# RWKV pair step: full-width per-head products in PSUM, with matching strided evacuations

A Trainium2 kernel in raw Bass, reviewed for correctness before it was run.

## The reference

~~~python
import jax
import jax.numpy as jnp
from jax import lax
import numpy as np
D_MODEL = 2048
BATCH = 1
SEQ = 256
DEPTH = 2
PLE_DIM = 256
EPS = 1e-6
RW_HEAD_DIM = 64
RW_WIDTH = D_MODEL // 4
RW_HEADS = RW_WIDTH // RW_HEAD_DIM
RW_DECAY_RANK = 32
RW_AAA_RANK = 32
RW_GATE_RANK = 96
RW_LN_EPS = 64e-5
RW_COLS = 3 * RW_WIDTH + RW_DECAY_RANK + RW_AAA_RANK + RW_GATE_RANK
GD_HEAD_DIM = 128
GD_WIDTH = 3 * D_MODEL // 8
GD_HEADS = GD_WIDTH // GD_HEAD_DIM
GD_CONV = 5
GD_CHUNK = 64
GD_COLS = 4 * GD_WIDTH + 4 * GD_HEADS
ML_V_DIM = 128
ML_QK_DIM = 64
ML_WIDTH = D_MODEL - RW_WIDTH - GD_WIDTH
ML_HEADS = ML_WIDTH // ML_V_DIM
ML_CHUNK = 64
ML_GATE_CAP = 15.0
ML_COLS = 2 * ML_HEADS * ML_QK_DIM + 2 * ML_WIDTH + 4 * ML_HEADS
N_IN = RW_COLS + GD_COLS + ML_COLS
D_FF = 11 * D_MODEL // 4
FFN_CONV = 3
kernel_name = "hybrid_rwkv7_gdn_mlstm_encoder"
def _rms_norm(x, g):
    xf = x.astype(jnp.float32)
    y = xf * lax.rsqrt(jnp.mean(xf * xf, axis=-1, keepdims=True) + EPS)
    return (y * g.astype(jnp.float32)).astype(x.dtype)
def _l2_normalize(x):
    xf = x.astype(jnp.float32)
    return xf * lax.rsqrt(jnp.sum(xf * xf, axis=-1, keepdims=True) + 1e-6)
def _softcap(x):
    return ML_GATE_CAP * jnp.tanh(x / ML_GATE_CAP)
def _dwconv_centred(x, w):
    K, C = w.shape
    return lax.conv_general_dilated(
        x, w[:, None, :].astype(x.dtype), window_strides=(1,),
        padding=[(K // 2, K // 2)], dimension_numbers=("NWC", "WIO", "NWC"),
        feature_group_count=C)
def _token_shift_bidir(z, mu):
    prev = jnp.pad(z[:, :-1], ((0, 0), (1, 0), (0, 0)))
    nxt = jnp.pad(z[:, 1:], ((0, 0), (0, 1), (0, 0)))
    return z + mu[0] * (prev - z) + mu[1] * (nxt - z)
def _heads_first(x):
    return jnp.swapaxes(x, 1, 2)
def _dir_stack_shared(x):
    return jnp.stack([x, jnp.flip(x, axis=2)])
def _dir_stack_gate(g):
    g = jnp.transpose(g, (2, 0, 3, 1))
    return jnp.stack([g[0], jnp.flip(g[1], axis=-1)])
def _dir_merge(y):
    return jnp.swapaxes(y[0] + jnp.flip(y[1], axis=2), 1, 2)
def _rw_time_major(fwd, bwd):
    B, T = fwd.shape[:2]
    s = jnp.stack([fwd, jnp.flip(bwd, axis=1)])
    return jnp.moveaxis(s, 2, 0).reshape(T, 2, B, RW_HEADS, RW_HEAD_DIM)
def _rwkv7_mix(z, mu, w0, w2, a0, a2, g2, k_k, k_a, r_k, ln_g, ln_b):
    B, T, _ = z.shape
    z = _token_shift_bidir(z, mu).astype(jnp.float32)
    W = RW_WIDTH
    r, k, v, zw, za, zg = jnp.split(
        z, [W, 2 * W, 3 * W, 3 * W + RW_DECAY_RANK, 3 * W + RW_DECAY_RANK + RW_AAA_RANK], axis=-1)
    w_log = -jax.nn.softplus(-(w0 + jnp.einsum("btr,drc->btdc", jnp.tanh(zw), w2))) - 0.5
    decay = jnp.exp(-jnp.exp(w_log))
    a = jax.nn.sigmoid(a0 + jnp.einsum("btr,drc->btdc", za, a2))
    g = jax.nn.sigmoid(zg) @ g2
    kk = _l2_normalize((k * k_k).reshape(B, T, RW_HEADS, RW_HEAD_DIM)).reshape(B, T, W)
    kd = k[:, :, None, :] * (1.0 + (a - 1.0) * k_a)
    bvec = kk[:, :, None, :] * a
    xs = (_rw_time_major(r, r), _rw_time_major(decay[:, :, 0], decay[:, :, 1]),
          _rw_time_major(kd[:, :, 0], kd[:, :, 1]), _rw_time_major(v, v),
          _rw_time_major(-kk, -kk), _rw_time_major(bvec[:, :, 0], bvec[:, :, 1]))
    def step(S, inp):
        r_t, w_t, k_t, v_t, a_t, b_t = inp
        sa = jnp.einsum("dbhij,dbhj->dbhi", S, a_t)
        S = S * w_t[..., None, :] + sa[..., :, None] * b_t[..., None, :] + v_t[..., :, None] * k_t[..., None, :]
        return S, jnp.einsum("dbhij,dbhj->dbhi", S, r_t)
    S0 = jnp.zeros((2, B, RW_HEADS, RW_HEAD_DIM, RW_HEAD_DIM), jnp.float32)
    _, ys = lax.scan(step, S0, xs)
    y = jnp.moveaxis(ys[:, 0] + jnp.flip(ys[:, 1], axis=0), 0, 1)
    mean = jnp.mean(y, axis=-1, keepdims=True)
    var = jnp.mean(jnp.square(y - mean), axis=-1, keepdims=True)
    y = ((y - mean) * lax.rsqrt(var + RW_LN_EPS)).reshape(B, T, W) * ln_g + ln_b
    coef = jnp.sum(r.reshape(B, T, 1, RW_HEADS, RW_HEAD_DIM) * kd.reshape(B, T, 2, RW_HEADS, RW_HEAD_DIM) * r_k,
                   axis=(2, 4))
    bonus = (coef[..., None] * v.reshape(B, T, RW_HEADS, RW_HEAD_DIM)).reshape(B, T, W)
    return (y + bonus) * g
def _chunk_gated_delta(q, k, v, g, beta):
    *lead, T, dk = q.shape
    dv = v.shape[-1]
    C = GD_CHUNK
    n = T // C
    q = q.reshape(*lead, n, C, dk)
    k = k.reshape(*lead, n, C, dk)
    v = v.reshape(*lead, n, C, dv)
    g = jnp.cumsum(g.reshape(*lead, n, C), axis=-1)
    beta = beta.reshape(*lead, n, C)
    incl = jnp.tril(jnp.ones((C, C), dtype=bool))
    strict = jnp.tril(jnp.ones((C, C), dtype=bool), -1)
    diff = g[..., :, None] - g[..., None, :]
    decay = jnp.where(incl, jnp.exp(jnp.where(incl, diff, 0.0)), 0.0)
    kb = k * beta[..., None]
    L = jnp.where(strict, jnp.einsum("...id,...jd->...ij", kb, k) * decay, 0.0)
    eye = jnp.eye(C, dtype=q.dtype)
    rhs = jnp.concatenate([v * beta[..., None], kb * jnp.exp(g)[..., None]], axis=-1)
    sol = lax.linalg.triangular_solve(eye + L, rhs, left_side=True, lower=True, unit_diagonal=True)
    u, w = sol[..., :dv], sol[..., dv:]
    intra = jnp.where(incl, jnp.einsum("...id,...jd->...ij", q, k) * decay, 0.0)
    front = lambda a: jnp.moveaxis(a, len(lead), 0)
    def step(S, inp):
        q_c, k_c, u_c, w_c, g_c, a_c = inp
        v_new = u_c - jnp.einsum("...cd,...de->...ce", w_c, S)
        o = jnp.einsum("...cd,...de->...ce", q_c * jnp.exp(g_c)[..., None], S) + a_c @ v_new
        g_last = g_c[..., -1:]
        k_w = k_c * jnp.exp(g_last - g_c)[..., None]
        S = S * jnp.exp(g_last)[..., None] + jnp.einsum("...cd,...ce->...de", k_w, v_new)
        return S, o
    S0 = jnp.zeros((*lead, dk, dv), jnp.float32)
    _, o = lax.scan(step, S0, (front(q), front(k), front(u), front(w), front(g), front(intra)))
    return jnp.moveaxis(o, 0, len(lead)).reshape(*lead, T, dv)
def _gated_deltanet_mix(z, conv_w, a_log, dt_bias, norm_g):
    B, T, _ = z.shape
    qkv, zgate, za, zb = jnp.split(z, [3 * GD_WIDTH, 4 * GD_WIDTH, 4 * GD_WIDTH + 2 * GD_HEADS], axis=-1)
    qkv = jax.nn.silu(_dwconv_centred(qkv, conv_w)).astype(jnp.float32)
    q, k, v = jnp.split(qkv, 3, axis=-1)
    q = _l2_normalize(q.reshape(B, T, GD_HEADS, GD_HEAD_DIM)) * GD_HEAD_DIM ** -0.5
    k = _l2_normalize(k.reshape(B, T, GD_HEADS, GD_HEAD_DIM))
    v = v.reshape(B, T, GD_HEADS, GD_HEAD_DIM)
    za = za.astype(jnp.float32).reshape(B, T, 2, GD_HEADS)
    g = -jnp.exp(a_log) * jax.nn.softplus(za + dt_bias)
    beta = jax.nn.sigmoid(zb.astype(jnp.float32).reshape(B, T, 2, GD_HEADS))
    o = _chunk_gated_delta(_dir_stack_shared(_heads_first(q)), _dir_stack_shared(_heads_first(k)),
                           _dir_stack_shared(_heads_first(v)), _dir_stack_gate(g), _dir_stack_gate(beta))
    o = _dir_merge(o)
    o = _rms_norm(o, norm_g) * jax.nn.silu(zgate.astype(jnp.float32).reshape(B, T, GD_HEADS, GD_HEAD_DIM))
    return o.reshape(B, T, GD_WIDTH)
def _mlstm_chunked(q, k, v, ig, lf):
    *lead, T, dk = q.shape
    dv = v.shape[-1]
    C = ML_CHUNK
    n = T // C
    q = q.reshape(*lead, n, C, dk)
    k = k.reshape(*lead, n, C, dk)
    v = v.reshape(*lead, n, C, dv)
    ig = ig.reshape(*lead, n, C)
    b = jnp.cumsum(lf.reshape(*lead, n, C), axis=-1)
    incl = jnp.tril(jnp.ones((C, C), dtype=bool))
    front = lambda a: jnp.moveaxis(a, len(lead), 0)
    def step(carry, inp):
        c_mat, n_vec, m = carry
        q_c, k_c, v_c, i_c, b_c = inp
        log_w = jnp.where(incl, b_c[..., :, None] - b_c[..., None, :] + i_c[..., None, :], -jnp.inf)
        log_prev = b_c + m[..., None]
        m_t = jnp.maximum(log_prev, jnp.max(log_w, axis=-1))
        prev_scale = jnp.exp(log_prev - m_t)
        w = jnp.exp(log_w - m_t[..., None]) * jnp.einsum("...td,...sd->...ts", q_c, k_c)
        num = prev_scale[..., None] * jnp.einsum("...td,...de->...te", q_c, c_mat) + w @ v_c
        den = prev_scale * jnp.einsum("...td,...d->...t", q_c, n_vec) + jnp.sum(w, axis=-1)
        h = num / jnp.maximum(jnp.abs(den), jnp.exp(-m_t))[..., None]
        log_end = b_c[..., -1:] - b_c + i_c
        m_new = jnp.maximum(b_c[..., -1] + m, jnp.max(log_end, axis=-1))
        decay_prev = jnp.exp(b_c[..., -1] + m - m_new)
        k_w = k_c * jnp.exp(log_end - m_new[..., None])[..., None]
        c_mat = decay_prev[..., None, None] * c_mat + jnp.einsum("...sd,...se->...de", k_w, v_c)
        n_vec = decay_prev[..., None] * n_vec + jnp.sum(k_w, axis=-2)
        return (c_mat, n_vec, m_new), h
    init = (jnp.zeros((*lead, dk, dv), jnp.float32), jnp.zeros((*lead, dk), jnp.float32),
            jnp.zeros(tuple(lead), jnp.float32))
    _, h = lax.scan(step, init, (front(q), front(k), front(v), front(ig), front(b)))
    return jnp.moveaxis(h, 0, len(lead)).reshape(*lead, T, dv)
def _mlstm_mix(z, i_bias, f_bias, norm_g):
    B, T, _ = z.shape
    qk = ML_HEADS * ML_QK_DIM
    q, k, v, o, zi, zf = jnp.split(
        z.astype(jnp.float32),
        [qk, 2 * qk, 2 * qk + ML_WIDTH, 2 * qk + 2 * ML_WIDTH, 2 * qk + 2 * ML_WIDTH + 2 * ML_HEADS], axis=-1)
    q = _heads_first(q.reshape(B, T, ML_HEADS, ML_QK_DIM))
    k = _heads_first(k.reshape(B, T, ML_HEADS, ML_QK_DIM)) * ML_QK_DIM ** -0.5
    v = _heads_first(v.reshape(B, T, ML_HEADS, ML_V_DIM))
    ig = _softcap(zi.reshape(B, T, 2, ML_HEADS) + i_bias)
    lf = jax.nn.log_sigmoid(_softcap(zf.reshape(B, T, 2, ML_HEADS) + f_bias))
    h = _mlstm_chunked(_dir_stack_shared(q), _dir_stack_shared(k), _dir_stack_shared(v),
                       _dir_stack_gate(ig), _dir_stack_gate(lf))
    h = _dir_merge(h)
    h = _rms_norm(h, norm_g.reshape(ML_HEADS, ML_V_DIM)) * jax.nn.sigmoid(o.reshape(B, T, ML_HEADS, ML_V_DIM))
    return h.reshape(B, T, ML_WIDTH)
def setup_inputs(seed: int = 0) -> dict:
    key = jax.random.key(seed)
    ks = jax.random.split(key, 32)
    nrm = lambda i, shape: jax.random.normal(ks[i], shape, jnp.float32)
    uni = lambda i, shape, lo, hi: jax.random.uniform(ks[i], shape, jnp.float32, lo, hi)
    L, D = DEPTH, D_MODEL
    return {
        "x": nrm(0, (BATCH, SEQ, D)),
        "p": nrm(1, (L, BATCH, SEQ, PLE_DIM)),
        "norm_mix": 1.0 + 0.02 * nrm(2, (L, D)),
        "w_in": nrm(3, (L, D, N_IN)) * D ** -0.5,
        "rw_shift_mu": uni(4, (L, 2, RW_COLS), 0.0, 0.5),
        "rw_w0": uni(5, (L, 2, RW_WIDTH), -4.0, 1.0),
        "rw_w2": nrm(6, (L, 2, RW_DECAY_RANK, RW_WIDTH)) * RW_DECAY_RANK ** -0.5,
        "rw_a0": 0.1 * nrm(7, (L, 2, RW_WIDTH)),
        "rw_a2": nrm(8, (L, 2, RW_AAA_RANK, RW_WIDTH)) * RW_AAA_RANK ** -0.5,
        "rw_g2": nrm(9, (L, RW_GATE_RANK, RW_WIDTH)) * RW_GATE_RANK ** -0.5,
        "rw_k_k": 0.85 + 0.02 * nrm(10, (L, RW_WIDTH)),
        "rw_k_a": 1.0 + 0.02 * nrm(11, (L, RW_WIDTH)),
        "rw_r_k": 0.1 * nrm(12, (L, RW_HEADS, RW_HEAD_DIM)),
        "rw_ln_g": 1.0 + 0.02 * nrm(13, (L, RW_WIDTH)),
        "rw_ln_b": 0.02 * nrm(14, (L, RW_WIDTH)),
        "gd_conv_w": nrm(15, (L, GD_CONV, 3 * GD_WIDTH)) * GD_CONV ** -0.5,
        "gd_a_log": jnp.log(uni(16, (L, 2, GD_HEADS), 1.0, 16.0)),
        "gd_dt_bias": uni(17, (L, 2, GD_HEADS), -4.6, -2.3),
        "gd_norm_g": 1.0 + 0.02 * nrm(18, (L, GD_HEAD_DIM)),
        "ml_i_bias": 0.1 * nrm(19, (L, 2, ML_HEADS)),
        "ml_f_bias": uni(20, (L, 2, ML_HEADS), 3.0, 6.0),
        "ml_norm_g": 1.0 + 0.02 * nrm(21, (L, ML_WIDTH)),
        "w_out": nrm(22, (L, D, D)) * D ** -0.5,
        "norm_ffn": 1.0 + 0.02 * nrm(23, (L, D)),
        "w_up": nrm(24, (L, D, 2 * D_FF)) * D ** -0.5,
        "ffn_conv_w": nrm(25, (L, FFN_CONV, 2 * D_FF)) * FFN_CONV ** -0.5,
        "ffn_conv_b": 0.02 * nrm(26, (L, 2 * D_FF)),
        "w_down": nrm(27, (L, D_FF, D)) * D_FF ** -0.5,
        "norm_ple": 1.0 + 0.02 * nrm(28, (L, D)),
        "w_ple_gate": nrm(29, (L, D, D)) * D ** -0.5,
        "w_ple_proj": nrm(30, (L, PLE_DIM, D)) * PLE_DIM ** -0.5,
        "norm_final": 1.0 + 0.02 * nrm(31, (D,)),
    }
def reference(x, p, norm_mix, w_in, rw_shift_mu, rw_w0, rw_w2, rw_a0, rw_a2, rw_g2, rw_k_k, rw_k_a,
              rw_r_k, rw_ln_g, rw_ln_b, gd_conv_w, gd_a_log, gd_dt_bias, gd_norm_g, ml_i_bias, ml_f_bias,
              ml_norm_g, w_out, norm_ffn, w_up, ffn_conv_w, ffn_conv_b, w_down, norm_ple, w_ple_gate,
              w_ple_proj, norm_final):
    h = x
    for i in range(DEPTH):
        u = _rms_norm(h, norm_mix[i])
        z = u @ w_in[i]
        z_rw, z_gd, z_ml = jnp.split(z, [RW_COLS, RW_COLS + GD_COLS], axis=-1)
        y_rw = _rwkv7_mix(z_rw, rw_shift_mu[i], rw_w0[i], rw_w2[i], rw_a0[i], rw_a2[i], rw_g2[i],
                          rw_k_k[i], rw_k_a[i], rw_r_k[i], rw_ln_g[i], rw_ln_b[i])
        y_gd = _gated_deltanet_mix(z_gd, gd_conv_w[i], gd_a_log[i], gd_dt_bias[i], gd_norm_g[i])
        y_ml = _mlstm_mix(z_ml, ml_i_bias[i], ml_f_bias[i], ml_norm_g[i])
        y = jnp.concatenate([y_rw, y_gd, y_ml], axis=-1).astype(h.dtype)
        h = h + y @ w_out[i]
        u = _rms_norm(h, norm_ffn[i])
        up = _dwconv_centred(u @ w_up[i], ffn_conv_w[i]) + ffn_conv_b[i]
        gate, val = jnp.split(up, 2, axis=-1)
        h = h + (jax.nn.silu(gate) * val) @ w_down[i]
        u = _rms_norm(h, norm_ple[i])
        h = h + jax.nn.sigmoid(u @ w_ple_gate[i]) * (p[i] @ w_ple_proj[i])
    return _rms_norm(h, norm_final)
_drawn_inputs = setup_inputs
def setup_inputs(seed=0):
    import zlib
    import numpy as np
    out = dict(_drawn_inputs(seed))
    spreads = {}
    factors = {'rw_a0': 3.849,
     'rw_k_k': 8.0,
     'rw_k_a': 6.556,
     'rw_ln_g': 7.572,
     'rw_ln_b': 6.572,
     'gd_norm_g': 5.737,
     'ml_i_bias': 8.0,
     'ml_norm_g': 6.421,
     'norm_ffn': 2.924,
     'ffn_conv_b': 2.965,
     'norm_ple': 8.0,
     'norm_final': 2.881}
    for name, (base, spread) in spreads.items():
        noise = np.random.default_rng([zlib.crc32(name.encode()), seed]).standard_normal(out[name].shape)
        drawn = base * np.exp(spread * noise) if base else spread * noise
        out[name] = jnp.asarray(drawn.astype(out[name].dtype))
    for name, factor in factors.items():
        out[name] = (out[name] * factor).astype(out[name].dtype)
    return out
~~~

## The kernel before

This version passed the check below.

Parts that the change does not touch are left out, as marked.

~~~python
from contextlib import ExitStack
import math
import concourse.bass as bass
from concourse import mybir
from concourse.bass import ds
F32 = mybir.dt.float32
F32R = mybir.dt.float32r
BF16 = mybir.dt.bfloat16
I16 = mybir.dt.int16
ALU = mybir.AluOpType
ACT = mybir.ActivationFunctionType
AX_X = mybir.AxisListType.X
P = 128
EPS = 1e-6
RW_LN_EPS = 64e-5
ML_GATE_CAP = 15.0
KAPPA = math.exp(-0.5)
def trunk(nc, x, p, norm_mix, w_in, rw_shift_mu, rw_w0, rw_w2, rw_a0, rw_a2, rw_g2, rw_k_k, rw_k_a,
          rw_r_k, rw_ln_g, rw_ln_b, gd_conv_w, gd_a_log, gd_dt_bias, gd_norm_g, ml_i_bias, ml_f_bias,
          ml_norm_g, w_out, norm_ffn, w_up, ffn_conv_w, ffn_conv_b, w_down, norm_ple, w_ple_gate,
          w_ple_proj, norm_final, out):
    DEPTH, D, N_IN = w_in.shape
    T = x.shape[1]
    NT = T // P
    KT = D // P
    RW = rw_w0.shape[2]
    RC = RW // P
    RD, RG = rw_w2.shape[2], rw_g2.shape[1]
    GH = gd_a_log.shape[2]
    GW = GH * P
    MH = ml_i_bias.shape[2]
    MW = MH * P
    GP, MP = GH // 2, MH // 2
    TAPS, FTAPS = gd_conv_w.shape[1], ffn_conv_w.shape[1]
    FF = w_down.shape[1]
    FT = FF // P
    PLE = p.shape[3]
    assert NT == 2 and GP == MP and rw_a2.shape[2] == RD and 2 * RD <= 64 and GH % 2 == 0 and MH % 2 == 0
    RING, KS = 4, 2
    KSLOTS = KT // KS
# ... lines 41 to 44 left out
    GT_W, MT_W = GW + 4 * GH, 2 * MW + 4 * MH
# ... lines 46 to 52 left out
    NB = len(blocks)
    MIXED, BY_CHANNEL = ("rw", "lora", "gdq"), ("rw", "lora", "gdq", "mlq")
# ... lines 55 to 60 left out
    NO = D // 512
    NU = FT // 4
    SL_IN = 0
    SL_OUT = SL_IN + KSLOTS * NB
    SL_UP = SL_OUT + KSLOTS * NO
    SL_DOWN = SL_UP + 2 * KSLOTS * NU
    SL_PLE = SL_DOWN + NO * FT // KS
    SL = SL_PLE + KSLOTS * NO
    AHEAD = RING - 1
    TURN_SLOT = 3
    OUT_SLOTS = 2 * NO
    assert OUT_SLOTS * (GP + 1) == KSLOTS * NO and OUT_SLOTS % RING == 0
    OUT_ROWS = [(0, 1)] + [(RW // P // KS + g, (RW + GW) // P // KS + g) for g in range(GP)]
    OUT_BANKS = ((1, 5), (1, 5), (1, 5), (2, 6))
# ... lines 75 to 84 left out
    PT = -(-NR // P)
    with ExitStack() as ctx:
        def mono(ap, k=None):
            return ap.rearrange("p a c -> p (a c)")
        def sem(name):
            return ctx.enter_context(nc.semaphore(name))
# ... lines 91 to 98 left out
        H = sb("H", [P, NT, D])
# ... lines 100 to 106 left out
        UA = at("UA", [P, KT - 4, T], u_place + 8192)
# ... lines 108 to 119 left out
        LEVELS, HB = 6, P // 2
# ... lines 121 to 146 left out
        Z = sb("Z", [P, zwords])
        scores = [sb("scores0", [P, 4, 4, P]), at("scores1", [P, 4, 4, P], sc1_place)]
        TN = [sb(f"TN{d}", [P, 4, P]) for d in range(2)]
        TT = [sb(f"TT{d}", [P, 4, P]) for d in range(2)]
        xs_place = place
        XS = [sb(f"XS{d}", [P, 4, P]) for d in range(2)]
# ... lines 153 to 156 left out
        AR = [at(f"AR{d}", [P, NT, 2, P], u_place + 4096 + 2048 * d) for d in range(2)]
        ARC = [AR, [at(f"odd_ar{d}", [P, NT, 2, P], odd_ar + 2048 * d) for d in range(2)]]
        KB = [at(f"KB{d}", [P, 2, T], u_place + 2048 * d) for d in range(2)]
# ... lines 160 to 165 left out
        YB = sb("YB", [P, NT, D])
# ... lines 167 to 204 left out
        ps = [ctx.enter_context(nc.psum_tensor(f"ps{i}", [P, 512], F32)) for i in range(8)]
        NAMES = """consts masks h_in rows_in mixp_in pin_in proj_in nf_in mixp_free w2_in mln_in
# ... lines 207 to 218 left out
        S = {n: sem(n) for n in NAMES}
        block = ctx.enter_context(nc.Block())
        FIRST = (0, NT - 1)
        LAST_COL = (P - 1, 0)
        LEV = LEVELS
        SMALL = 4
        assert LEV == SMALL + 2 and 1 << (SMALL + 1) == 32
        EARLY = HALVES = (slice(0, HB), slice(HB, P))
        LATE = EARLY[::-1]
        def bc(ap, n):
            return ap.unsqueeze(2).to_broadcast([ap.shape[0], ap.shape[1], n])
        def bmid(ap, n):
            return ap.unsqueeze(1).to_broadcast([ap.shape[0], n, ap.shape[1]])
        w_in_v = w_in.rearrange("l (k p) n -> l p k n", p=P)
        w_out_v = w_out.rearrange("l (k p) n -> l p k n", p=P)
# ... lines 234 to 236 left out
        ROW_SRC = (("norm0", lambda L: norm_mix[L].rearrange("(c p) -> c p", p=P), KT),
# ... lines 238 to 252 left out
        def row_pieces():
            for name, src, n in ROW_SRC:
                r, done = rows[name], 0
                while done < n:
                    k = min(n - done, P - (r + done) % P)
                    yield done, (r + done) // P, (r + done) % P, k, src
                    done += k
        ROWS_TOTAL = 16 * len(list(row_pieces()))
        def mixer_params(L):
            yield lnp[:, 0, :], rw_ln_g[L].partition_broadcast(P)
            yield lnp[:, 1, :], rw_ln_b[L].partition_broadcast(P)
            yield gdn[:, :], gd_norm_g[L].partition_broadcast(P)
            for i, src in enumerate((gd_dt_bias, gd_a_log, ml_i_bias, ml_f_bias)):
                yield gpar[:, i, :], src[L].rearrange("d h -> (d h)").partition_broadcast(P)
        MIXP_TOTAL = 16 * len(list(mixer_params(0)))
        def ml_flat(d):
            return scores[d][:, :, :, :].rearrange("p a b c -> p (a b c)")[:, 0:4 * T]\
                .rearrange("p (h j t) -> p h j t", h=2, j=2)
        def ml_diag(d):
            flat = scores[d][:, :, :, :].rearrange("p a b c -> p (a b c)")
            return [flat[:, h * 2 * T:(h + 1) * 2 * T].rearrange("p (u c) -> p u c", c=P)[:, 0:4:3, :] for h in range(2)]
        def third(ap, k):
            return ap.rearrange("p (k c) -> p k c", k=k)
        def up_buf(g):
            return YB[:, 1, 4 * T * g:4 * T * (g + 1)].rearrange("p (c t) -> p c t", t=T)
        weighted = Z[:, D:(NT + 1) * D].rearrange("p (t c) -> p t c", t=NT)
        blk_raw = YB[:, 0, RW:RW + RC * T].rearrange("p (c t) -> p c t", t=T)
        rstd_row = YB[:, 0, RW + 4 * T:RW + 5 * T]
        def up_raw(g):
            flat = lnp[:, :, :].rearrange("p a c -> p (a c)") if g else YB[:, 0, RW:RW + 4 * T]
            return flat.rearrange("p (c t) -> p c t", t=T)
        @block.sync
        def _(sp):
            for t in range(NT):
                sp.dma_start(H[:, t, :], x[0, t * P:(t + 1) * P, :]).then_inc(S["h_in"], 16)
            def load(slot, src, w, n, behind=None):
                sp.wait_ge(S["lo_ready"], n + (slot + 1))
                if behind:
                    sp.wait_ge(S[behind[0]], behind[1])
                sp.dma_start(ring[:, slot % RING, :, 0:w], src).then_inc(S[f"landed{slot % RING}"], 16)
            def load_rows(layer, pieces):
                for r, tile, p0, k, src in pieces:
                    a = src(layer)[r:r + k, :]
                    sp.dma_start(prow[p0:p0 + k, tile, 0:a.shape[1]], a).then_inc(S["rows_in"], 16)
            def opening_loads(layer, slot, n):
# ... lines 298 to 303 left out
            with sp.Fori(0, DEPTH) as L:
                base = sp.snap(L * SL)
                gated = sp.snap(L * NU + (NU + 1))
                for i, b in enumerate(blocks):
                    if i == 1:
                        sp.wait_ge(S["mixp_free"], L + 1)
                        for dst, src in mixer_params(L):
                            sp.dma_start(dst, src).then_inc(S["mixp_in"], 16)
                        sp.wait_ge(S["ut_ready"], L * 24 + 8)
                        sp.dma_start(w2sb[0:RD], rw_w2[L].rearrange("d r c -> r d c")).then_inc(S["w2_in"], 16)
# ... lines 314 to 358 left out
        def _(pool):
            def sel(dst, src, op, base, pattern, cm, fill=0.0):
                return pool.affine_select(out=dst, in_=src, compare_op=op, fill=fill, base=base,
                                          pattern=pattern, channel_multiplier=cm)
# ... lines 363 to 402 left out
            with pool.Fori(0, DEPTH) as L:
# ... lines 404 to 438 left out
                def rw_bonus(c, n):
                    pool.wait_ge(S["rw_yc"], n + 1)
                    pool.tensor_tensor(ch[:, 4, :], o2, o2, ALU.mult)
                    v4 = Vr[c % 2].rearrange("p t (h c) -> p (t h) c", c=64)
# ... lines 443 to 530 left out
        def _(pe):
# ... lines 532 to 600 left out
            def invert(m2, nt, between=None, inside=None):
# ... lines 602 to 604 left out
                for lv in range(LEV):
                    for d in range(2):
                        E, F = EARLY[d], LATE[d]
# ... lines 608 to 623 left out
                    for d in range(2):
                        E, F = EARLY[d], LATE[d]
# ... lines 626 to 646 left out
            def inverted(m2, d):
                if d:
                    pe.wait_ge(S["inv_tt1"], m2 * (LEV // 2) + LEV)
                else:
                    pe.wait_ge(S["inv_th"], m2 + 2)
            def turn_chunk(q, g, bank):
                pe.wait_ge(S["h_chunk"], q)
                for t in range(NT):
# ... lines 655 to 661 left out
            for L in range(DEPTH):
                base = pe.snap(L * SL)
                hq = L * (3 * NO)
                def turn_scales(q, bank):
                    pe.wait_ge(S["rstd_ready"], q)
                    for t in range(NT):
# ... lines 668 to 699 left out
                for i, (kind, b, c0, tiles) in enumerate(blocks):
# ... lines 701 to 708 left out
                    for k in range(KSLOTS):
# ... lines 710 to 718 left out
                        for c in range(len(tiles or ())):
                            off = 2 * RD * c if kind == "lora" else P * c
                            for kk in range(KS):
                                u = KS * k + kk
                                hi, lo = wparts(slot, kk, off, P)
                                mm(ps[g + c][:, :], hi, upair[:, u, :, :], u == 0, False)
                                last = mm(ps[g + c][:, 0:T], lo, uhi[:, u, :], False, u == KT - 1)
                        for t in range(0 if tiles else NT):
                            w = width((kind, b, c0, tiles))
# ... lines 728 to 742 left out
                def rw_pair(c, more):
# ... lines 744 to 747 left out
                    m2 = pe.snap(L * (2 * (RC + GP)) + c * 2)
                    ar, vt = ARC[c % 2], Vm[c % 2]
                    def output_scores():
                        if c:
                            pe.wait_ge(S["rw_yc"], n)
                        for d in range(2):
                            pe.wait_ge(S["rw_scc"], n8 + (d + 3))
                            for h in range(2):
                                for t in range(NT):
                                    hp = slice(64 * h, 64 * h + 64)
                                    last = mm(ps[4 * d + 1 + 2 * h][:, T * (1 - h) + t * P:T * (1 - h) + (t + 1) * P], KB[d][hp, 1, t * P:(t + 1) * P],
                                              ar[d][hp, t, 1, :], True, True)
                            last.then_inc(S["rw_sc"], 1)
                    def keys_turned():
                        for d in range(2):
                            pe.wait_ge(S["rw_scc"], n8 + (d + 5))
                            F = FIRST[d]
# ... lines 765 to 770 left out
                        rw_scores(c, 1)
                        pe.wait_ge(S["rw_scc"], n8 + 1)
                    def early_values():
                        pe.wait_ge(S["rw_scc"], n8 + 8)
                        pe.wait_ge(S["rw_vtc"], n + 1)
                        pe.wait_ge(S["rw_masked"], n4 + 2)
                        if more:
                            pe.wait_ge(S["rw_rn"], n + 2)
                            pe.wait_ge(S["rw_vtc"], n + 2)
                        for d in range(2):
                            F = FIRST[d]
                            for h in range(2):
                                last = mm(ps[4 * d + 3][:, 64 * h:64 * h + 64], scores[d][:, 0, 2 * h + F, :],
                                          vt[:, F, 64 * h:64 * h + 64], True, True)
                            last.then_inc(S["rw_pv"], 1)
                    hooks = {0: output_scores, 1: keys_turned, 4: early_values}
                    if not more:
                        hooks[3] = gate_sums
                    invert(m2, lambda d, j: scores[d][:, 2, j, :], hooks,
                           {(0, "x", 1): lambda: rw_scores(c, 0), (0, "t", 0): second_scores,
                            (0, "t", 1): lambda: pe.wait_ge(S["rw_scc"], n8 + 2)})
                    for d in range(2):
                        F = FIRST[d]
                        inverted(m2, d)
                        pe.wait_ge(S["rw_rf"], n2 + (d + 1))
                        for h in range(2):
                            last = mm(ps[4 * d][:, 64 * h:64 * h + 64], TT[d][:, 2 * h + F, :], rf[d][:, 0, 64 * h:64 * h + 64],
                                      True, True)
                        last.then_inc(S["rw_u"], 1)
                    if not more:
                        pe.wait_ge(S["gd_cumc"], L + 1)
                    for d in range(2):
                        F = FIRST[d]
                        pe.wait_ge(S["rw_uf"], n2 + (d + 1))
                        mm(ps[4 * d + 1][:, 0:P], KBt[d][:, 0, :], vt[:, F, :], True, False)
                        mm(ps[4 * d + 1][:, 0:P], KBt[d][:, 1, :], uf[d][:, 0, :], False, True).then_inc(S["rw_state"], 1)
                    for d in range(2):
                        B = 1 - FIRST[d]
                        pe.wait_ge(S["rw_s0"], n2 + (d + 1))
                        mm(ps[4 * d + 2][:, 0:P], ar[d][:, B, 0, :], S0[d][:, 0, :], True, False)
                        for h in range(2):
                            last = mm(ps[4 * d + 2][:, 64 * h:64 * h + 64], scores[d][:, 0, 2 * h + B, :],
                                      vt[:, B, 64 * h:64 * h + 64], False, h == 1)
                        last.then_inc(S["rw_pv2"], 1)
                    for d in range(2):
                        B = 1 - FIRST[d]
                        pe.wait_ge(S["rw_rf2"], n2 + (d + 1))
                        for h in range(2):
                            last = mm(ps[4 * d][:, P + 64 * h:P + 64 * h + 64], TT[d][:, 2 * h + B, :],
                                      rf[d][:, 1, 64 * h:64 * h + 64], True, True)
                        last.then_inc(S["rw_u2"], 1)
                    for d in range(2):
                        pe.wait_ge(S["rw_uf2"], n2 + (d + 1))
                    if more:
                        rw_coefficients(n + 1)
                        rw_strict(c + 1, pe.snap(n2 + 2))
                    pe.wait_ge(S["rw_masked"], n4 + 4)
                    for d in range(2):
                        F, B = FIRST[d], 1 - FIRST[d]
                        y = ps[4 * d + 3]
                        mm(y[:, B * P:(B + 1) * P], ar[d][:, B, 1, :], S0[d][:, 0, :], True, False)
                        for t, u in ((B, 1), (F, 0)):
                            for h in range(2):
                                o_ = y[:, t * P + 64 * h:t * P + 64 * h + 64]
                                mm(o_, scores[d][:, 1, 2 * h + t, :], vt[:, t, 64 * h:64 * h + 64], False, False)
                                last = mm(o_, scores[d][:, 3, 2 * h + t, :], uf[d][:, u, 64 * h:64 * h + 64], False, True)
                        last.then_inc(S["rw_y"], 1)
                pe.wait_ge(S["lora_ready"], L * 4 + RC)
                rw_coefficients(pe.snap(L * RC))
                pe.wait_ge(S["blk_evac"], nb + NB)
                rw_strict(0, pe.snap(L * (2 * RC)))
                pe.wait_ge(S["gate_ready"], L + 1)
                for c in range(RC):
                    rw_pair(c, c < RC - 1)
                pe.wait_ge(S["ml_g"], L + 1)
                for j in range(2):
                    for d in range(2):
                        for t in range(NT):
# ... lines 849 to 882 left out
                def ml_back():
                    pe.wait_ge(S["ml_rows"], L + 1)
                    for j, rowt in enumerate((TN[0], TT[0])):
                        rr = mono(rowt[0:MH, :, :], 4)
                        for d in range(2):
# ... lines 888 to 917 left out
                for i in range(GP):
# ... lines 919 to 971 left out
                    for d in range(2):
                        F = FIRST[d]
# ... lines 974 to 979 left out
                    for d in range(2):
                        F = FIRST[d]
# ... lines 982 to 988 left out
                    for d in range(2):
                        B = 1 - FIRST[d]
# ... lines 991 to 996 left out
                    for d in range(2):
                        B = 1 - FIRST[d]
# ... lines 999 to 1002 left out
                    for d in range(2):
                        B = 1 - FIRST[d]
# ... lines 1005 to 1013 left out
                for s in range(OUT_SLOTS):
                    if s > 1 and s % 2:
                        turn_chunk(hq + (NO + s // 2), s // 2 - 1, 2 * (s // 2 - 1))
                    out_slot(GP, s, [(2 * i, 2 * i + 1) for i in range(NO)])
                def up_block(n, la, g, opening=False):
                    pe.wait_ge(S["up_vsum" if g else "up_gsum"], n + 1)
                    if opening and g:
# ... lines 1021 to 1086 left out
        def _(act):
# ... lines 1088 to 1138 left out
            def rw_decays(c, n2, d):
# ... lines 1140 to 1146 left out
                act.drain()
                a(third(ew[d][:, 2, :], 2), ahead_of[d], ACT.Copy, scale=-1.0).then_inc(S["rw_exp"], 1)
            def t1(m2, between=None):
                ml = act.snap(m2 * LEV)
# ... lines 1151 to 1174 left out
            def split_hi(base, landed, first, end):
                for slot in range(first, end):
                    w = slot_width(slot)
                    act.wait_ge(S[f"landed{slot % RING}"], landed + 16 * (slot // RING + 1))
                    act.wait_ge(S["slot_done"], base + (slot + 1))
                    a(whi[:, slot % RING, :, 0:w], ring[:, slot % RING, :, 0:w], ACT.Copy).then_inc(S["hi_ready"], 1)
            def turned_hi(psum_sem, hi_sem, q8, row=None, groups=range(4), first=0):
                for g in groups:
# ... lines 1183 to 1198 left out
            for L in range(DEPTH):
# ... lines 1200 to 1271 left out
                for i, (kind, b, c0, tiles) in enumerate(blocks):
                    end = SL_IN + KSLOTS * (i + 1)
                    for k in range(1, KSLOTS + 1):
# ... lines 1275 to 1280 left out
                        if i == 0 and k == KSLOTS:
                            act.wait_ge(S["rep_psum"], L * 2 + 1)
                            a(rstd_row, ps[3][:, 0:T], ACT.Copy).then_inc(S["rep_ready"], 1)
                        if k == 1 and i:
                            centre(i - 1)
# ... lines 1286 to 1318 left out
                def rw_pair(c, more):
# ... lines 1320 to 1323 left out
                    for h in range(2):
                        for d in range(2):
                            act.wait_ge(S["rw_sc"], n6 + (d + 1))
                            a(scores[d][:, 0:2, 2 * h:2 * h + 2, :],
                              ps[4 * d + 2 - h][:, :].rearrange("p (t k c) -> p k t c", t=2, k=2), ACT.Copy).then_inc(S["rw_scc"], 1)
                    def between_levels(lv):
                        if lv == 0:
                            for d in range(2):
                                act.wait_ge(S["rw_sc"], n6 + (d + 3))
                                for h in range(2):
                                    last = a(scores[d][:, 3, 2 * h:2 * h + 2, :],
                                             third(ps[4 * d + 1 + 2 * h][:, T * (1 - h):T * (2 - h)], 2), ACT.Copy)
                                last.then_inc(S["rw_scc"], 1)
                            if more:
                                rw_keys(c + 1)
                        if lv == 1:
                            for d in range(2):
                                act.wait_ge(S["rw_sc"], n6 + (d + 5))
                                a(mono(KBt[d][:, :, :], 2), ps[4 * d + 3][:, T:2 * T], ACT.Copy).then_inc(S["rw_scc"], 1)
                            if more:
                                rw_factors(c + 1)
                                rw_norms(c + 1, n + 1, True, False)
                            else:
                                rw_rstd(n - 1)
                        if more and lv == 2:
                            rw_norms(c + 1, n + 1, False, True)
                        if more and lv in (3, 4):
                            rw_decays(c + 1, n2 + 2, lv - 3)
                        if not more:
                            gate_factors(lv)
                    t1(m2, between_levels)
                    for src, dst, k, done in (("rw_u", uf, 0, "rw_uf"), ("rw_pv2", rf, 1, "rw_rf2"), ("rw_u2", uf, 1, "rw_uf2")):
                        for d in range(2):
                            bank = {"rw_u": ps[4 * d][:, 0:P], "rw_pv2": ps[4 * d + 2][:, 0:P], "rw_u2": ps[4 * d][:, P:2 * P]}[src]
                            act.wait_ge(S[src], n2 + (d + 1))
                            a(dst[d][:, k, :], bank, ACT.Copy).then_inc(S[done], 1)
                for c in range(RC):
                    rw_pair(c, c < RC - 1)
                rw_rstd(act.snap(L * RC + (RC - 1)))
                def ml_pair(n2, lv):
                    if lv == 2:
                        for d in range(2):
                            act.wait_ge(S["ml_arg"], n2 + (d + 1))
                            a(ml_flat(d), ml_flat(d), ACT.Exp, scale=-1.0).then_inc(S["ml_d"], 1)
                def turned_out(q):
                    for t in range(NT):
                        act.wait_ge(S["yt_psum"], q + (t + 1))
                        a(yhi[:, :, t * P:(t + 1) * P], third(ps[(1, 5)[t]][:, :], 4), ACT.Copy).then_inc(S["yt_hi"], 1)
                def partial_out(ng, sg, i):
                    act.wait_ge(S["wo_added"], ng + (i - 1))
                    act.wait_ge(S["slot_done"], sg + (RING + SL_OUT + 2 * i + 2))
                    for t in range(NT):
                        last = a(partial[i % 2][:, t, :], ps[OUT_BANKS[i][t]][:, :], ACT.Copy)
                    last.then_inc(S["wo_evac"], 1)
                def split_out(sg, lg, slot):
                    split_hi(sg, lg, SL_OUT + slot, SL_OUT + slot + 1)
                for i in range(GP):
# ... lines 1381 to 1397 left out
                    for d in range(2):
                        for j in range(2):
                            act.wait_ge(S["gd_arg"], n4 + (2 * d + j + 1))
                            a(scores[d][:, j, :, :], scores[d][:, j, :, :], ACT.Exp).then_inc(S["gd_d"], 1)
                        if d == 0:
                            turned_out(act.snap(L * 8 + i * 2))
                    act.wait_ge(S["gd_vt"], n + 1)
                    a(mono(Vt, 4), ps[2][:, :], ACT.Copy).then_inc(S["gd_vtc"], 1)
                    act.wait_ge(S["gd_kt"], n + 1)
                    a(mono(OT, 4), ps[3][:, :], ACT.Copy).then_inc(S["gd_ktc"], 1)
                    split_out(sg, lg, 3)
                    split_out(sg, lg, 4)
# ... lines 1410 to 1419 left out
                    split_out(sg, lg, 8)
                    for src, dst, lo, done in (("gd_u", ufg, 0, "gd_uf"), ("gd_us", KBt, T, "gd_usc")):
                        if src == "gd_us":
                            partial_out(ng, sg, 2)
                            act.wait_ge(S["ml_ss"], n + 1)
                            rsqrt(st[:, 2, :], st[:, 1, :], 1.0 / P, epsb[:, 0:1]).then_inc(S["ml_rstd"], 1)
                        for d in range(2):
                            act.wait_ge(S[src], n2 + (d + 1))
                            a(mono(dst[d][:, :, :], 2), ps[4 * d][:, lo:lo + T], ACT.Copy).then_inc(S[done], 1)
                    split_out(sg, lg, 9)
                    if i < GP - 1:
# ... lines 1431 to 1457 left out
                def up_block(i, n, sli, lai, g, before):
# ... lines 1459 to 1472 left out
                    if before is None:
                        act.wait_ge(S["rep_psum"], L * 2 + 2)
                        a(rstd_row, ps[7][:, 0:T], ACT.Copy).then_inc(S["rep_ready"], 1)
                    act.wait_ge(S["slot_done"], sli + (RING + SL_UP + KSLOTS * (g + 1)))
                    act.wait_ge(S["up_vconv" if g else "up_gconv"], n + 1)
# ... lines 1478 to 1524 left out
            for h in range(2):
                cols = slice(h * D // 2, (h + 1) * D // 2)
                a(weighted[:, 1, cols], weighted[:, 1, cols], ACT.Copy, scale=small[:, 5:6]).then_inc(S["fin_out1"], 1)
        @block.vector
        def _(v):
# ... lines 1530 to 1533 left out
            MUL, ADD, SUB, MAX, MIN = ALU.mult, ALU.add, ALU.subtract, ALU.max, ALU.min
# ... lines 1535 to 1590 left out
            def invert(m2, between=None, before_last=None):
                ml = v.snap(m2 * LEV)
                for lv in range(LEV):
# ... lines 1594 to 1602 left out
                    for d in range(2):
# ... lines 1604 to 1612 left out
                        else:
                            v.tensor_copy(TT[0][EARLY[0], :, LATE[0]], third(ps[2][EARLY[0], 0:2 * P], 4)).then_inc(S["inv_th"], 1)
                    if between:
                        between(lv)
            def head_squares(fam, sq):
                v.drain()
                v.tensor_tensor(sq, OL, OL, MUL)
                v.drain()
                v.tensor_reduce(st[:, 1, :], sq, AX_X, ADD).then_inc(S[fam + "_ss"], 1)
            def head_out(i, n, fam, gain, gate, col):
                v.wait_ge(S[fam + "_rstd"], n + 1)
# ... lines 1624 to 1638 left out
            for L in range(DEPTH):
                sl = v.snap(L * SL)
                def rw_decays(c, d):
# ... lines 1642 to 1653 left out
                    F = FIRST[d]
# ... lines 1655 to 1675 left out
                for i, (kind, b, c0, tiles) in enumerate(blocks):
# ... lines 1677 to 1699 left out
                    if kind in BY_CHANNEL:
# ... lines 1701 to 1703 left out
                        for c, w in enumerate(tiles):
                            dst = zmq[:, 3 * b + c, :] if kind == "mlq" else blk_raw[0:w, c, :]
                            v.tensor_tensor(dst, ps[g + c][0:w, 0:T], dst, ADD)
                        v.drain()
                        if kind == "lora":
                            for c, w in enumerate(tiles):
                                dst = blk_raw[0:w, c, :]
                                last = v.tensor_tensor(dst, dst, rstd_row[0:w, :], MUL)
                        else:
                            dst = zmq[:, 3 * b:3 * b + 3, :] if kind == "mlq" else blk_raw[:, 0:len(tiles), :]
                            last = v.tensor_tensor(dst, dst, bmid(rstd_row, len(tiles)), MUL)
                    else:
                        v.wait_ge(S["slot_done"], sl + (RING + end))
# ... lines 1717 to 1723 left out
                NG, NM = 2 * GH, 2 * MH
                fy = gy[:, 0, :, NM:2 * NM]
                def gate_logs(lv):
                    if lv == 0:
                        v.tensor_tensor(gx[:, 0, :, 0:NG], zgt[:, :, GW:GW + NG], bmid(gpar[:, 0, :], NT), ADD)
                        v.tensor_scalar(gx[:, 0, :, NG:2 * NG], zgt[:, :, GW + NG:GW + 2 * NG], -1.0, None, MUL)
                        for j in range(2):
                            last = v.tensor_tensor(gy[:, 0, :, NM * j:NM * (j + 1)],
                                                   zmt[:, :, 2 * MW + NM * j:2 * MW + NM * (j + 1)], bmid(gpar[:, 2 + j, :], NT), ADD)
                        last.then_inc(S["ml_x"], 1)
                        v.drain()
                        v.scalar_tensor_tensor(gx[:, 1, :, :], gx[:, 0, :, :], -1.0, gx[:, 0, :, :], MUL, MAX).then_inc(S["gd_sp"], 1)
                    if lv == 2:
                        v.wait_ge(S["gd_ln"], L + 1)
                        v.scalar_tensor_tensor(gx[:, 2, :, :], gx[:, 0, :, :], 0.0, gx[:, 1, :, :], MAX, ADD)
                        v.drain()
                        v.scalar_tensor_tensor(gates[:, 0, :, :], gx[:, 2, :, 0:NG], -1.0, bmid(gpar[:, 1, :], NT), MUL, MUL)
# ... lines 1741 to 1746 left out
                    if lv == 4:
# ... lines 1748 to 1752 left out
                        v.wait_ge(S["ml_ln"], L + 1)
                        v.scalar_tensor_tensor(fy, fy, 0.0, gy[:, 1, :, NM:2 * NM], MAX, ADD)
                        v.drain()
                        v.tensor_scalar(fy, fy, -1.0, None, MUL).then_inc(S["ml_g"], 1)
                gflat = gates[:, :, :, :].rearrange("p k t g -> p (k t g)").rearrange("p (a h) -> p a h", h=GH)
                def gd_prepare(i):
                    if i == 0:
                        v.wait_ge(S["gd_exp"], L + 1)
                        v.wait_ge(S["gd_silu"], L * 2 + 2)
                    q_, k_, v_ = (zgd[:, ds(i * 2 + GH * j, 2), :] for j in range(3))
                    v.tensor_copy(gs[:, :, :], gflat[:, :, ds(i * 2, 2)])
                    v.tensor_copy(chg, v_)
                    v.tensor_tensor(KB[0][:, :, :], q_, q_, MUL)
                    v.tensor_tensor(KB[1][:, :, :], k_, k_, MUL).then_inc(S["gd_sq"], 1)
                o2 = mono(OL[:, 0:2, :], 2)
                def rw_variance(n):
                    v.wait_ge(S["rw_sqd"], n + 1)
                    v.tensor_reduce(st[:, 1, :], ch[:, 4, :].rearrange("p (g c) -> p g c", c=64), AX_X, ADD).then_inc(S["rw_var"], 1)
                def rw_start(n2):
                    for d in range(2):
                        v.wait_ge(S["rw_nt"], n2 + (d + 1))
                        v.tensor_copy(st[:, 3, d:d + 1], ps[4 * d][:, 0:1])
                        for h in range(2):
                            v.copy_predicated(mono(scores[d][:, 2, 2 * h:2 * h + 2, :]), mono(pred[d][:, :, :]).bitcast(I16),
                                              ps[4 * d + h][:, 0:T])
                        invert_start(d, scores[d][:, 2, :, :])
                def rw_pair(c, more):
                    n = v.snap(L * RC + c)
                    n2 = v.snap(n * 2)
                    m2 = v.snap(L * (2 * (RC + GP)) + c * 2)
                    def between_levels(lv):
                        if c and lv == 0:
                            rw_variance(n - 1)
                        if more and lv in (0, 1):
                            rw_decays(c + 1, lv)
                        if lv == 4:
                            for d in range(2):
                                v.wait_ge(S["rw_pv"], n2 + (d + 1))
                                v.tensor_copy(rf[d][:, 0, :], ps[4 * d + 3][:, 0:P]).then_inc(S["rw_rf"], 1)
                        if not more:
                            gate_logs(lv)
                    invert(m2, between_levels)
                    for d in range(2):
                        v.wait_ge(S["rw_state"], n2 + (d + 1))
                        v.scalar_tensor_tensor(S0[d][:, 0, :], ps[4 * d + 1][:, 0:P], mid[d][:, 3 + c % 2:4 + c % 2], headones[:, :],
                                               MUL, MUL).then_inc(S["rw_s0"], 1)
                    if more:
                        rw_coefficients(c + 1, n + 1)
                        rw_start(v.snap(n2 + 2))
                    if c:
                        v.wait_ge(S["rw_done"], n)
                    v.wait_ge(S["rw_y"], n2 + 1)
                    v.tensor_copy(o2, ps[3][:, 0:T])
                    v.drain()
                    v.wait_ge(S["rw_y"], n2 + 2)
                    v.tensor_tensor(o2, o2, ps[7][:, 0:T], ADD).then_inc(S["rw_yc"], 1)
                    if not more:
                        gd_prepare(0)
                v.tensor_copy(scores[1][:, 2, :, :], bmid(ident[:, :], 4))
                v.wait_ge(S["masks"], 1)
                for d in range(2):
                    v.memset(TT[d][LATE[d], :, EARLY[d]], 0.0)
                v.wait_ge(S["mixp_in"], L * MIXP_TOTAL + MIXP_TOTAL)
                rw_coefficients(0, v.snap(L * RC))
                rw_start(v.snap(L * (2 * RC)))
                for c in range(RC):
                    rw_pair(c, c < RC - 1)
                rw_variance(v.snap(L * RC + (RC - 1)))
                v.memset(V1[:, :, :, P:P + 1], 1.0)
                v.wait_ge(S["ml_rt"], L + 1)
                lf_r, F_r, e_r, M_r, m_r = (mono(b_[0:MH, :, :], 4) for b_ in (XS[0], XS[1], TN[0], TN[1], TT[0]))
                v.tensor_copy(lf_r, ps[6][0:MH, :])
                v.drain()
                def halves(ap):
                    return ap[:, 0:T], ap[:, T:2 * T][:, ::-1]
                for o_, i_ in zip(halves(F_r), halves(lf_r)):
                    v.tensor_tensor_scan(o_, i_, i_, 0.0, ADD, ALU.bypass)
                v.drain()
                v.tensor_tensor(e_r, ps[1][0:MH, :], F_r, SUB)
# ... lines 1832 to 1835 left out
                for d in range(2):
                    v.tensor_copy(mrow[d], M_r[:, d * T:(d + 1) * T])
                v.tensor_tensor(m_r, F_r, M_r, ADD).then_inc(S["ml_rows"], 1)
                v.wait_ge(S["ml_back"], L + 1)
                v.tensor_copy(mgates[:, 0:2, :, :].rearrange("p k t g -> p (k t g)"), ps[6][:, 0:8 * MH]).then_inc(S["ml_backc"], 1)
# ... lines 1841 to 1890 left out
                for i in range(GP):
# ... lines 1892 to 1937 left out
                    for d in range(2):
                        F = FIRST[d]
# ... lines 1940 to 1952 left out
                    for d in range(2):
                        B = 1 - FIRST[d]
# ... lines 1955 to 2089 left out
_INS = ["x", "p", "norm_mix", "w_in", "rw_shift_mu", "rw_w0", "rw_w2", "rw_a0", "rw_a2", "rw_g2", "rw_k_k", "rw_k_a",
# ... lines 2091 to 2093 left out
def kernel(**inputs):
# ... lines 2095 to 2100 left out
    for name in _INS:
        a = _np.ascontiguousarray(inputs[name])
        arrays[f"in_{name}_dram"] = a
        args.append(nc.dram_tensor(f"in_{name}_dram", a.shape, _mybir.dt.from_np(a.dtype), kind="ExternalInput").ap())
    shape = _np.asarray(inputs["x"]).shape
    args.append(nc.dram_tensor("out_0_dram", shape, _mybir.dt.float32, kind="ExternalOutput").ap())
# ... lines 2107 to 2110 left out
~~~

## The change

The per-head products of a two-head RWKV pair (early values, U, carried values, output) stop slicing the moving operand to 64 columns. Each head now multiplies the full 128-column pair, so a product yields four 64-column groups per 256-column span, of which groups 0 and 3 are the heads' own. New views `own` and `own2` select those groups for the state products, which write only them, and for the ScalarE and VectorE evacuations, which pack them back into the compact `rf`, `uf` and `OL` layouts. Semaphores and their counts stay as they were.

~~~diff
--- before.py
+++ after.py
@@ -270,8 +270,12 @@
                 .rearrange("p (h j t) -> p h j t", h=2, j=2)
         def ml_diag(d):
             flat = scores[d][:, :, :, :].rearrange("p a b c -> p (a b c)")
             return [flat[:, h * 2 * T:(h + 1) * 2 * T].rearrange("p (u c) -> p u c", c=P)[:, 0:4:3, :] for h in range(2)]
+        def own(ap):
+            return ap.rearrange("p (g c) -> p g c", c=64)[:, 0:4:3, :]
+        def own2(ap):
+            return ap.rearrange("p (t g c) -> p t g c", t=NT, c=64)[:, :, 0:4:3, :]
         def third(ap, k):
             return ap.rearrange("p (k c) -> p k c", k=k)
         def up_buf(g):
             return YB[:, 1, 4 * T * g:4 * T * (g + 1)].rearrange("p (c t) -> p c t", t=T)
@@ -779,10 +783,9 @@
                             pe.wait_ge(S["rw_vtc"], n + 2)
                         for d in range(2):
                             F = FIRST[d]
                             for h in range(2):
-                                last = mm(ps[4 * d + 3][:, 64 * h:64 * h + 64], scores[d][:, 0, 2 * h + F, :],
-                                          vt[:, F, 64 * h:64 * h + 64], True, True)
+                                last = mm(ps[4 * d + 3][:, P * h:P * h + P], scores[d][:, 0, 2 * h + F, :], vt[:, F, :], True, True)
                             last.then_inc(S["rw_pv"], 1)
                     hooks = {0: output_scores, 1: keys_turned, 4: early_values}
                     if not more:
                         hooks[3] = gate_sums
@@ -793,10 +796,9 @@
                         F = FIRST[d]
                         inverted(m2, d)
                         pe.wait_ge(S["rw_rf"], n2 + (d + 1))
                         for h in range(2):
-                            last = mm(ps[4 * d][:, 64 * h:64 * h + 64], TT[d][:, 2 * h + F, :], rf[d][:, 0, 64 * h:64 * h + 64],
-                                      True, True)
+                            last = mm(ps[4 * d][:, P * h:P * h + P], TT[d][:, 2 * h + F, :], rf[d][:, 0, :], True, True)
                         last.then_inc(S["rw_u"], 1)
                     if not more:
                         pe.wait_ge(S["gd_cumc"], L + 1)
                     for d in range(2):
@@ -806,19 +808,17 @@
                         mm(ps[4 * d + 1][:, 0:P], KBt[d][:, 1, :], uf[d][:, 0, :], False, True).then_inc(S["rw_state"], 1)
                     for d in range(2):
                         B = 1 - FIRST[d]
                         pe.wait_ge(S["rw_s0"], n2 + (d + 1))
-                        mm(ps[4 * d + 2][:, 0:P], ar[d][:, B, 0, :], S0[d][:, 0, :], True, False)
+                        mm(own(ps[4 * d + 2][:, 0:T]), ar[d][:, B, 0, :], S0[d][:, 0, :], True, False)
                         for h in range(2):
-                            last = mm(ps[4 * d + 2][:, 64 * h:64 * h + 64], scores[d][:, 0, 2 * h + B, :],
-                                      vt[:, B, 64 * h:64 * h + 64], False, h == 1)
+                            last = mm(ps[4 * d + 2][:, P * h:P * h + P], scores[d][:, 0, 2 * h + B, :], vt[:, B, :], False, h == 1)
                         last.then_inc(S["rw_pv2"], 1)
                     for d in range(2):
                         B = 1 - FIRST[d]
                         pe.wait_ge(S["rw_rf2"], n2 + (d + 1))
                         for h in range(2):
-                            last = mm(ps[4 * d][:, P + 64 * h:P + 64 * h + 64], TT[d][:, 2 * h + B, :],
-                                      rf[d][:, 1, 64 * h:64 * h + 64], True, True)
+                            last = mm(ps[4 * d][:, T + P * h:T + P * h + P], TT[d][:, 2 * h + B, :], rf[d][:, 1, :], True, True)
                         last.then_inc(S["rw_u2"], 1)
                     for d in range(2):
                         pe.wait_ge(S["rw_uf2"], n2 + (d + 1))
                     if more:
@@ -827,14 +827,14 @@
                     pe.wait_ge(S["rw_masked"], n4 + 4)
                     for d in range(2):
                         F, B = FIRST[d], 1 - FIRST[d]
                         y = ps[4 * d + 3]
-                        mm(y[:, B * P:(B + 1) * P], ar[d][:, B, 1, :], S0[d][:, 0, :], True, False)
+                        mm(own(y[:, B * T:(B + 1) * T]), ar[d][:, B, 1, :], S0[d][:, 0, :], True, False)
                         for t, u in ((B, 1), (F, 0)):
                             for h in range(2):
-                                o_ = y[:, t * P + 64 * h:t * P + 64 * h + 64]
-                                mm(o_, scores[d][:, 1, 2 * h + t, :], vt[:, t, 64 * h:64 * h + 64], False, False)
-                                last = mm(o_, scores[d][:, 3, 2 * h + t, :], uf[d][:, u, 64 * h:64 * h + 64], False, True)
+                                o_ = y[:, t * T + P * h:t * T + P * h + P]
+                                mm(o_, scores[d][:, 1, 2 * h + t, :], vt[:, t, :], False, False)
+                                last = mm(o_, scores[d][:, 3, 2 * h + t, :], uf[d][:, u, :], False, True)
                         last.then_inc(S["rw_y"], 1)
                 pe.wait_ge(S["lora_ready"], L * 4 + RC)
                 rw_coefficients(pe.snap(L * RC))
                 pe.wait_ge(S["blk_evac"], nb + NB)
@@ -1353,11 +1353,11 @@
                             gate_factors(lv)
                     t1(m2, between_levels)
                     for src, dst, k, done in (("rw_u", uf, 0, "rw_uf"), ("rw_pv2", rf, 1, "rw_rf2"), ("rw_u2", uf, 1, "rw_uf2")):
                         for d in range(2):
-                            bank = {"rw_u": ps[4 * d][:, 0:P], "rw_pv2": ps[4 * d + 2][:, 0:P], "rw_u2": ps[4 * d][:, P:2 * P]}[src]
+                            bank = {"rw_u": ps[4 * d][:, 0:T], "rw_pv2": ps[4 * d + 2][:, 0:T], "rw_u2": ps[4 * d][:, T:2 * T]}[src]
                             act.wait_ge(S[src], n2 + (d + 1))
-                            a(dst[d][:, k, :], bank, ACT.Copy).then_inc(S[done], 1)
+                            a(third(dst[d][:, k, :], 2), own(bank), ACT.Copy).then_inc(S[done], 1)
                 for c in range(RC):
                     rw_pair(c, c < RC - 1)
                 rw_rstd(act.snap(L * RC + (RC - 1)))
                 def ml_pair(n2, lv):
@@ -1763,9 +1763,9 @@
                     v.tensor_copy(gs[:, :, :], gflat[:, :, ds(i * 2, 2)])
                     v.tensor_copy(chg, v_)
                     v.tensor_tensor(KB[0][:, :, :], q_, q_, MUL)
                     v.tensor_tensor(KB[1][:, :, :], k_, k_, MUL).then_inc(S["gd_sq"], 1)
-                o2 = mono(OL[:, 0:2, :], 2)
+                o2h = OL[:, 0:2, :].rearrange("p t (h c) -> p t h c", c=64)
                 def rw_variance(n):
                     v.wait_ge(S["rw_sqd"], n + 1)
                     v.tensor_reduce(st[:, 1, :], ch[:, 4, :].rearrange("p (g c) -> p g c", c=64), AX_X, ADD).then_inc(S["rw_var"], 1)
                 def rw_start(n2):
@@ -1787,9 +1787,9 @@
                             rw_decays(c + 1, lv)
                         if lv == 4:
                             for d in range(2):
                                 v.wait_ge(S["rw_pv"], n2 + (d + 1))
-                                v.tensor_copy(rf[d][:, 0, :], ps[4 * d + 3][:, 0:P]).then_inc(S["rw_rf"], 1)
+                                v.tensor_copy(third(rf[d][:, 0, :], 2), own(ps[4 * d + 3][:, 0:T])).then_inc(S["rw_rf"], 1)
                         if not more:
                             gate_logs(lv)
                     invert(m2, between_levels)
                     for d in range(2):
@@ -1801,12 +1801,12 @@
                         rw_start(v.snap(n2 + 2))
                     if c:
                         v.wait_ge(S["rw_done"], n)
                     v.wait_ge(S["rw_y"], n2 + 1)
-                    v.tensor_copy(o2, ps[3][:, 0:T])
+                    v.tensor_copy(o2h, own2(ps[3][:, :]))
                     v.drain()
                     v.wait_ge(S["rw_y"], n2 + 2)
-                    v.tensor_tensor(o2, o2, ps[7][:, 0:T], ADD).then_inc(S["rw_yc"], 1)
+                    v.tensor_tensor(o2h, o2h, own2(ps[7][:, :]), ADD).then_inc(S["rw_yc"], 1)
                     if not more:
                         gd_prepare(0)
                 v.tensor_copy(scores[1][:, 2, :, :], bmid(ident[:, :], 4))
                 v.wait_ge(S["masks"], 1)
~~~

## The check

The check is the build for the chip, then a run in the instruction-level simulator with its race detector on. The run must end, and the outputs must be finite and agree with the reference within bounds. The ways it can end:

A. it passes
B. a data race: two accesses to the same memory (SBUF, PSUM or DRAM) that nothing orders, a PSUM bank conflict among them
C. a semaphore race: a wait that different increments can meet, or an increment or clear that is not ordered with a wait and can change what the wait sees
D. deadlock or hang: instructions wait on each other for ever, whether the build finds the cycle, the simulator stops, or the run times out
E. NaN or inf turns up in an output or on the way
F. wrong values: finite, but they differ from the reference by more than the check allows
G. a read of memory that was never written or still holds another tile's data, or an access out of bounds
H. the build refuses the kernel: no space, an operand or instruction that the hardware rules do not allow, or a check of the builder such as low-precision accumulation
I. the chip stops the program with an error

## The review, before the run

**Layout.** `own` splits 256 columns into four groups of 64, and `0:4:3` picks groups 0 and 3. Head 0 writes columns 0:128 and its own half is 0:64, group 0. Head 1 writes 128:256 and its own half is 192:256, group 3. `own2` does the same for each `t` over 512 columns, matching `y[:, t * T + P * h:...]`. `third(dst, 2)` and `o2h` restore the compact order. Safe.

**Accumulation bits (bank 4d+2 and y in 4d+3).** The state product, first in its bank with start True, now writes only groups 0 and 3. The next product, start False, covers 128 columns: 64 hold a partial sum and 64 do not.
- The Trainium skill ("PSUM — Partial Sum Buffer") says the starting matmul clears the bits of the whole 2 KiB bank, and a strided output sets bits only on the columns it addresses.
- Own columns therefore add. Foreign columns overwrite, then add in the `scores[d][:, 3, ...]` product.
- The F half of `y` has no start of its own, but the old code relied on the same clear.
- Foreign columns are finite and never read.

**Bank 4d, now all 512 columns.** U goes to 0:256 and U2 to 256:512. U follows `inverted(m2, d)`, and the GD step already evacuates `gd_u` and `gd_us` from the same halves. ScalarE's U read is closed by `rw_uf`, its U2 read by the unconditional `rw_uf2` waits before `rw_strict` rewrites 0:256. Safe.

**Bank 4d+2, 0:256.** The `rw_s0` wait puts the write after VectorE's inversion work. The `rw_rf2` wait closes the read. Safe.

**Bank 4d+3, early values, 0:256 instead of 0:128.** `output_scores` for h=1 used 0:256 and the turned keys 256:512. `rw_scc` rises 4+2+2=8 per pair, and `early_values` waits `n8 + 8`, so both are evacuated. The waits on `rw_rn` and `rw_vtc` at `n + 2` cover the next pair's preparation. VectorE's read is closed by `rw_rf` before U.

**Bank 4d+3, y, 0:512 instead of 0:256.** The keys at 256:512 were evacuated before `early_values`. In the next pair, `output_scores` waits `rw_yc` at `n` before touching the bank, and `keys_turned` comes later in PE order. The waits show level 0 uses other banks: scores go to 2, 6, 1 and 5. T reuses 2 and 6 after `n8 + 1` and `n8 + 2`, which leaves X for 0 and 4.

**Least trusted place: the widened columns of banks 3 and 7** against helpers whose bodies are not shown.
- `rw_coefficients(n + 1)` is issued just before `y`, and VectorE consumes it with no wait by PE before `y`. Had it lived in bank 3 or 7, the old `y` would already have been a bank conflict, and the old version passed.
- `gate_sums` is closed by `gd_cumc` just before the write to 4d+1, which points at that bank. In columns 0:128 of banks 3 or 7, `early_values` would already have overwritten it.

**Semaphores.** No wait or increment moved; each `last` is still the final matmul of its group. No new hang or count hazard.

**Build rules.**
- An output shaped unlike its moving operand already occurs: `ps[g + c][:, :]` against `upair[:, u, :, :]`. The new output has two free dimensions with an even innermost run.
- The `tensor_tensor` on `o2h` and `own2` has three free dimensions. The Trainium skill ("DVE: scalar operands, raw-bit mode, write accounting and state across instructions") gives that layout three 3-D patterns, and partitions are not one of them.
- Only one tensor input is in PSUM.
- VectorE's old `o2` has no remaining visible use there. The pool's `o2` cannot be that function's local, so it is not removed.

**Numerics.** Own columns get the same products in the same order. `rw_masked` still gates the scores, so the cross-head products use masked, finite data.

A 0.87, B 0.04, C 0.01, D 0.01, E 0.01, F 0.02, G 0.01, H 0.03, I 0.00

Forecast: A

## The result

The version passed the check. It also gave the right result on a Trainium2 chip.

## Why

The change does not move any wait or increment. It widens what is written and read inside banks that the passing version already used at the same points. Three things therefore had to hold: the accumulation bits, the deadness of the newly covered columns, and the match between each product and its evacuation.

**Accumulation bits, banks 4d+2 and 4d+3.** The starting product is `mm(own(y[:, B * T:(B + 1) * T]), ar[d][:, B, 1, :], S0[d][:, 0, :], True, False)`. It clears the bits of the whole bank and sets them only on groups 0 and 3 of the B half.
- The first `scores` product of head 0 then covers columns 0:128 of that half. It adds on 0:64, on top of the state part, and overwrites 64:128.
- Head 1 overwrites 128:192 and adds on 192:256.
- The F half is clear everywhere, so its first products overwrite and the `scores[d][:, 3, ...]` products add.

No own column loses a term, and no foreign column adds onto old bytes. The carried values in 4d+2 follow the same pattern.

Two slips here would give finite wrong values (not run). Leaving the state output contiguous over 128 columns would put head 1's state part in group 1, which nobody reads. A start flag on the first `scores` product of a head would overwrite the state part.

**Columns that are newly covered.**
- Early values take 0:256 of bank 4d+3 instead of 0:128. ScalarE increments `rw_scc` four times for the first scores, twice at level 0 and twice at level 1, which is eight per pair. `pe.wait_ge(S["rw_scc"], n8 + 8)` therefore follows the reads of the output scores (0:256) and of the turned keys (256:512).
- `y` takes 0:512 of the same bank. VectorE's early read is closed by `rw_rf`, on which PE waits before U. In the next pair `output_scores` waits on `rw_yc` before it writes 4d+3.
- U takes 0:256 of bank 4d and U2 takes 256:512. U is read before `rw_uf`, on which the state product waits. U2 is read before `rw_uf2`, on which PE waits before `rw_strict` writes 4d again.

Bank conflicts are judged by bank and quadrant, so widening within a bank adds no new pair of colliding engines at these points. For the newly covered columns, what remained to check was an overwrite of live data.

**Product against evacuation.** Head 0 is at `P * 0`, whose own half is group 0. Head 1 is at `P * 1`, whose own half is group 3. `own` and `own2` take `0:4:3`, which is groups 0 and 3. `third(rf[d][:, 0, :], 2)` and `third(dst[d][:, k, :], 2)` fill all 128 columns, so the full-width moving operands `rf[d][:, 0, :]` and `uf[d][:, u, :]` read nothing unwritten.

Had U2 stayed at `P + P * h` while ScalarE read `T:2 * T`, it would have written 128:384. The read of columns 448:512 would then have found bytes that U2 did not write, and the read of 256:320 would have found head 1's foreign group (not run).

**What the evidence does not settle.** The banks and columns used by `rw_coefficients` and `gate_sums`, and most of those used by the inversion levels, are not visible. The pass agrees with their staying clear of live data but does not show which columns they use. No timing is shown, so nothing says whether the wider products are faster.

## On a chip

A simulator pass leaves open whether the silicon's written-bits treat a strided starting product as the model does; the Trainium skill ("PSUM — Partial Sum Buffer") reports that on trn2 a strided output sets bits only on the columns it addresses. The run on a Trainium2 chip gave the right result, which closes this for the inputs used. Nothing shown covers other inputs or the speed.

## The review in hindsight

The forecast A was right. The deciding step was the one on accumulation bits: "Own columns therefore add. Foreign columns overwrite, then add". It followed the starting product through the strided view and found that every own column keeps all its terms.

The second deciding step was the column accounting per bank, with the count of eight for `rw_scc` set against `n8 + 8`.

One step is stated more firmly than the code allows. "VectorE consumes it with no wait by PE before `y`" depends on `rw_strict`, which PE runs in between and whose body is left out. The conclusion stands either way. If PE does wait there for VectorE's use of the coefficients, they are already consumed before `y`. If it does not, the old version would have met a bank conflict in banks 3 or 7, as the review argues. The argument for `gate_sums` likewise rests on the earlier pass, and it covers only columns 0:128 of banks 3 and 7.

## What to carry to other kernels

When a matmul output in PSUM is widened or made strided inside an accumulation group, work out column by column which bits the starting product leaves set, and check that every column read later got all its terms. For each bank, list the columns that are newly covered and find the wait that closes the last read of each. Check the read view against the write offsets with numbers, because a mismatch can yield finite wrong values with no error. Even if the banks and the order of use do not change, the overwriting of live data in the newly covered columns remains a hazard to check, beside the bits and the views.
